# A change to a kernel

A Trainium2 kernel in Tile. Each change is traced through the code before it is run; then its result is given, and at the end why.

## The inputs

From the reference program:

~~~python
D_MODEL = 1024
BATCH = 1
SEQ = 1024
DEPTH = 1
GRID_W = 64
CTX_LEN = 256
CONV_DIM = 512
CONV_WIDTH = 31
MLSTM_HEADS = 4
MLSTM_HEAD_DIM = 128
MLSTM_DIM = MLSTM_HEADS * MLSTM_HEAD_DIM
MIX_DIM = CONV_DIM + MLSTM_DIM
N_GATES = 2 * 2 * MLSTM_HEADS
Q_OFF = 2 * CONV_DIM
K_OFF = Q_OFF + MLSTM_DIM
V_OFF = K_OFF + MLSTM_DIM
O_OFF = V_OFF + MLSTM_DIM
G_OFF = O_OFF + MLSTM_DIM
IN_DIM = G_OFF + N_GATES
K_SCALE = MLSTM_HEAD_DIM ** -0.5
CHUNK = 64
D_FF = 2816
FFN_CONV_WIDTH = 3
N_MOD = 6
EPS = 1e-6
kernel_name = 'hybrid_conformer_mlstm_prefix_block'
_drawn_inputs = setup_inputs
def setup_inputs(seed: int = 0) -> dict:
    key = jax.random.key(seed)
    ks = jax.random.split(key, 20)
    def nrm(k, shape, std):
        return std * jax.random.normal(k, shape, jnp.float32)
    x = nrm(ks[0], (BATCH, SEQ, D_MODEL), 1.0)
    c = nrm(ks[1], (BATCH, D_MODEL), 1.0)
    ctx = nrm(ks[2], (BATCH, CTX_LEN, D_MODEL), 1.0)
    c_ctx = nrm(ks[3], (D_MODEL,), 1.0)
    w_ada = nrm(ks[4], (DEPTH, D_MODEL, N_MOD * D_MODEL), 0.5 * D_MODEL ** -0.5)
    b_ada = nrm(ks[5], (DEPTH, N_MOD * D_MODEL), 0.02)
    norm_g = 1.0 + nrm(ks[6], (DEPTH, 4, D_MODEL), 0.02)
    w_in = nrm(ks[7], (DEPTH, D_MODEL, IN_DIM), D_MODEL ** -0.5)
    f_bias = jnp.linspace(3.0, 6.0, MLSTM_HEADS, dtype=jnp.float32) + nrm(ks[8], (DEPTH, 2, 1, MLSTM_HEADS), 0.1)
    i_bias = nrm(ks[9], (DEPTH, 2, 1, MLSTM_HEADS), 0.1)
    b_gates = jnp.concatenate([i_bias, f_bias], axis=2).reshape(DEPTH, N_GATES)
    conv_w = nrm(ks[10], (DEPTH, CONV_WIDTH, CONV_DIM), CONV_WIDTH ** -0.5)
    conv_b = nrm(ks[11], (DEPTH, CONV_DIM), 0.02)
    conv_ln_g = 1.0 + nrm(ks[12], (DEPTH, CONV_DIM), 0.02)
    conv_ln_b = nrm(ks[13], (DEPTH, CONV_DIM), 0.02)
    mlstm_norm_g = 1.0 + nrm(ks[14], (DEPTH, MLSTM_DIM), 0.02)
    w_out = nrm(ks[15], (DEPTH, MIX_DIM, D_MODEL), MIX_DIM ** -0.5)
    w_up = nrm(ks[16], (DEPTH, D_MODEL, 2 * D_FF), D_MODEL ** -0.5)
    ffn_conv_w = nrm(ks[17], (DEPTH, FFN_CONV_WIDTH, D_FF), FFN_CONV_WIDTH ** -0.5)
    ffn_conv_b = nrm(ks[18], (DEPTH, D_FF), 0.02)
    w_down = nrm(ks[19], (DEPTH, D_FF, D_MODEL), D_FF ** -0.5)
    return {'x': x, 'c': c, 'ctx': ctx, 'c_ctx': c_ctx, 'w_ada': w_ada, 'b_ada': b_ada,
            'norm_g': norm_g, 'w_in': w_in, 'b_gates': b_gates, 'conv_w': conv_w,
            'conv_b': conv_b, 'conv_ln_g': conv_ln_g, 'conv_ln_b': conv_ln_b,
            'mlstm_norm_g': mlstm_norm_g, 'w_out': w_out, 'w_up': w_up,
            'ffn_conv_w': ffn_conv_w, 'ffn_conv_b': ffn_conv_b, 'w_down': w_down}
def setup_inputs(seed=0):
    import zlib
    import numpy as np
    out = dict(_drawn_inputs(seed))
    spreads = {}
    factors = {'norm_g': 3.256,
     'conv_b': 6.336,
     'conv_ln_g': 8.0,
     'conv_ln_b': 8.0,
     'mlstm_norm_g': 8.0,
     'ffn_conv_b': 8.0}
    for name, (base, spread) in spreads.items():
        noise = np.random.default_rng([zlib.crc32(name.encode()), seed]).standard_normal(out[name].shape)
        drawn = base * np.exp(spread * noise) if base else spread * noise
        out[name] = jnp.asarray(drawn.astype(out[name].dtype))
    for name, factor in factors.items():
        out[name] = (out[name] * factor).astype(out[name].dtype)
    return out
~~~

## The kernel

This version passes the check below.

~~~python
from contextlib import ExitStack, contextmanager
import concourse.bass as bass
import concourse.tile as tile
from concourse import mybir
from concourse.masks import make_identity
from concourse._compat import with_exitstack
F32 = mybir.dt.float32
F32R = mybir.dt.float32r
AF = mybir.ActivationFunctionType
ALU = mybir.AluOpType
P = 128
D = 1024
KT = D // P
NX = 1024
NC = 256
DFF = 2816
NFF = DFF // P
HD = 128
NH = 4
EPS = 1e-6
K_SCALE = HD ** -0.5
CW = 31
W = 64
NS = 308
@with_exitstack
def hybrid_block(ctx: ExitStack, tc: tile.TileContext, x, cx, cc, small, gb, w_ada,
                 wblk, wva, wvb, w_out, w_up, w_down, out):
    nc = tc.nc
    act, dve, pool, pe, sp = nc.scalar, nc.vector, nc.gpsimd, nc.tensor, nc.sync
    ctx.enter_context(tc.manual_schedule(engines={mybir.EngineType.SP}))
    const = ctx.enter_context(tc.tile_pool(name="const", bufs=1))
    s16 = ctx.enter_context(tc.tile_pool(name="s16", bufs=6))
    wp = ctx.enter_context(tc.tile_pool(name="wp", bufs=11))
    rawp = ctx.enter_context(tc.tile_pool(name="rawp", bufs=3))
    t4 = ctx.enter_context(tc.tile_pool(name="t4", bufs=10))
    sm = ctx.enter_context(tc.tile_pool(name="sm", bufs=2))
    mm = ctx.enter_context(tc.tile_pool(name="mm", bufs=4, space=bass.MemoryType.PSUM))
    tp = ctx.enter_context(tc.tile_pool(name="tp", bufs=4, space=bass.MemoryType.PSUM))
    dr = ctx.enter_context(tc.tile_pool(name="dr", bufs=1, space=bass.MemoryType.DRAM))
    def S16(dt=F32):
        return s16.tile([P, 4096], dt, tag="s16", name="s16")
    def WT(n=1024, dt=F32R):
        return wp.tile([P, n], dt, tag="w", name="w")
    def RAW(n=1024):
        return rawp.tile([P, n], F32, tag="raw", name="raw")
    def T4(dt=F32, n=1024):
        return t4.tile([P, n], dt, tag="t4", name="t4")
    def MM():
        return mm.tile([P, 512], F32, tag="mm", name="mm")
    def TP():
        return tp.tile([P, 512], F32, tag="tp", name="tp")
    def H2(n=512):
        return sm.tile([P, 512], F32, tag="h2", name="h2", bufs=8)[:, 0:n]
    def SM(n, tag, p=P, dt=F32, bufs=None):
        return sm.tile([p, n], dt, tag=tag, name=tag, bufs=bufs)
    @contextmanager
    def prio(off):
        save = tc.cur_priority
        tc.cur_priority = save + off
        yield
        tc.cur_priority = save
    ident = const.tile([P, P], F32, name="ident")
    make_identity(nc, ident)
    ones = const.tile([P, P], F32, name="ones")
    pool.memset(ones, 1.0)
    eps = const.tile([P, 1], F32, name="eps")
    pool.memset(eps, EPS)
    zero = const.tile([P, 1], F32, name="zero")
    pool.memset(zero, 0.0)
    mhalf = const.tile([P, 4], F32, name="mhalf")
    pool.memset(mhalf, -0.5)
    tri = []
    for d in range(2):
        m = const.tile([P, P], F32, name=f"tri{d}")
        pool.memset(m, 1.0)
        sgn = 1 if d == 0 else -1
        pool.affine_select(out=m, in_=m, pattern=[[sgn, P]], compare_op=ALU.is_ge, fill=0.0,
                           base=0, channel_multiplier=-sgn)
        tri.append(m)
    sml = const.tile([P, NS], F32, name="sml")
    sp.dma_start(sml, small)
    b_ada = sml[:, 0:48].rearrange("p (c k) -> p c k", k=KT)
    norm_g = sml[:, 48:80].rearrange("p (c k) -> p c k", k=KT)
    conv_b, ln_g, ln_b, hn_g = sml[:, 80:84], sml[:, 84:88], sml[:, 88:92], sml[:, 92:96]
    conv_w = sml[:, 96:220].rearrange("p (j t) -> p j t", t=CW)
    fw = sml[:, 220:286].rearrange("p (f t) -> p f t", t=3)
    fb = sml[:, 286:308]
    def split(raw, n=1024, eng=None):
        hi, lo = WT(n), WT(n)
        act.activation(out=hi, in_=raw, func=AF.Copy)
        (eng or pool).tensor_tensor(out=lo, in0=raw, in1=hi.bitcast(F32), op=ALU.subtract)
        return hi, lo
    def rsqrt_pow(out, v, n, tag, scale=1.0):
        w = SM(n, tag + "w")
        dve.tensor_scalar(out=w, in0=v, scalar1=scale, scalar2=EPS, op0=ALU.mult, op1=ALU.add)
        pool.tensor_tensor(out=out, in0=w, in1=mhalf[:, 0:n], op=ALU.pow)
    def run(g):
        for _ in g:
            pass
    def mm_block(o, w, hi, lo, ks=range(KT)):
        for k in ks:
            pe.matmul(o, w[0][:, k], hi[:, k], start=(k == 0), stop=False)
            pe.matmul(o, w[0][:, k], lo[:, k], start=False, stop=False)
            yield
        for k in ks:
            pe.matmul(o, w[1][:, k], hi[:, k], start=False, stop=(k == KT - 1))
            if k % 2:
                yield
    def load_raw(i):
        r = RAW()
        sp.dma_start(r, wblk[i])
        return r
    def split_blk(r, eng=None):
        hi, lo = split(r, eng=eng)
        return hi.rearrange("p (k n) -> p k n", k=8), lo.rearrange("p (k n) -> p k n", k=8)
    def load_blk(i):
        return split_blk(load_raw(i))
    xT = [S16().rearrange("p (k n) -> p k n", n=NX) for _ in range(2)]
    hT = []
    for hf in range(2):
        hi, lo = S16(F32R), S16(F32R)
        hT.append((hi.rearrange("p (k n) -> p k n", k=8), lo.rearrange("p (k n) -> p k n", k=8)))
    ss = SM(8, "ssx")
    rst = SM(8, "rstx")
    xt = {}
    AB = const.tile([P, 4, 8], F32, name="AB")
    mod = const.tile([P, 2, 6, 8], F32, name="mod")
    b1 = const.tile([P, 8], F32, name="b1")
    b4 = const.tile([P, 8], F32, name="b4")
    dve.tensor_scalar(out=b1, in0=b_ada[:, 1], scalar1=1.0, scalar2=None, op0=ALU.add)
    dve.tensor_scalar(out=b4, in0=b_ada[:, 4], scalar1=1.0, scalar2=None, op0=ALU.add)
    def x_load(hf):
        for t in range(4 * hf, 4 * hf + 4):
            xt[t] = T4()
            sp.dma_start(xt[t], x[t * P:(t + 1) * P, :])
    def x_norm(t):
        junk = hT[1][1][:, 2 * (t % 4):2 * (t % 4) + 2, :]
        act.activation(out=junk, in_=xt[t].rearrange("p (k n) -> p k n", k=2), func=AF.Square, accum_out=ss[:, t:t + 1])
        rsqrt_pow(rst[:, t:t + 1], ss[:, t:t + 1], 1, f"x{t % 2}", 1.0 / D)
        dve.tensor_scalar(out=xt[t], in0=xt[t], scalar1=rst[:, t:t + 1], scalar2=None, op0=ALU.mult)
    def x_pair(pr, PS):
        for q in range(4):
            ps = PS()
            for kk in range(2):
                for t in range(2):
                    pe.transpose(ps[:, kk * 256 + t * P:kk * 256 + (t + 1) * P],
                                 xt[2 * pr + t][:, (2 * q + kk) * P:(2 * q + kk + 1) * P], ident)
            dst = xT[q // 2][:, 2 * q % 4:2 * q % 4 + 2, pr * 256:(pr + 1) * 256]
            src = ps.rearrange("p (k n) -> p k n", k=2)
            if q % 2:
                dve.tensor_copy(out=dst, in_=src)
            else:
                act.copy(out=dst, in_=src)
    def silu_rows(dst, w, eng=None):
        sp.dma_start(dst[0:1, :], cc[w:w + 1, :])
        for hf in range(2):
            ps = TP()
            pe.matmul(ps, ones[0:1, :], dst[0:1, hf * 512:(hf + 1) * 512], start=True, stop=True)
            act.activation(out=dst[:, hf * 512:(hf + 1) * 512], in_=ps, func=AF.Silu)
    def mod_sum(r, s, w, ch, k):
        dve.scalar_tensor_tensor(out=r, in0=r, scalar=1.0, in1=s, op0=ALU.mult, op1=ALU.mult,
                                 accum_out=mod[:, w, ch, k:k + 1])
    def scale_shift(w, ch, A, B, g, ks=slice(0, KT)):
        one = b1 if ch == 0 else b4
        dve.tensor_tensor(out=A[:, ks], in0=mod[:, w, ch + 1, ks], in1=one[:, ks], op=ALU.add)
        dve.tensor_tensor(out=A[:, ks], in0=A[:, ks], in1=g[:, ks], op=ALU.mult)
        dve.tensor_tensor(out=B[:, ks], in0=mod[:, w, ch, ks], in1=b_ada[:, ch, ks], op=ALU.add)
    ada_raw = {}
    def mod_load(k):
        for ch in (1, 0):
            a = WT(1024, F32) if k < 2 else T4()
            sp.dma_start(a, w_ada[ch * KT + k])
            ada_raw[k, ch] = a
    def mod_k(k):
        for ch in (1, 0):
            mod_sum(ada_raw[k, ch], sx, 0, ch, k)
        scale_shift(0, 0, AB[:, 0], AB[:, 2], norm_g[:, 0], slice(k, k + 1))
    def mod_apply(k, hf):
        hi, lo = hT[hf]
        tmp = H2()
        src = xT[k // 4][:, k % 4, hf * 512:(hf + 1) * 512]
        if k >= 6 and hf:
            dve.tensor_scalar(out=tmp, in0=src, scalar1=AB[:, 0, k:k + 1], scalar2=AB[:, 2, k:k + 1], op0=ALU.mult,
                              op1=ALU.add)
            dve.tensor_copy(out=hi[:, k, :], in_=tmp)
        else:
            act.activation(out=tmp, in_=src, func=AF.Identity, scale=AB[:, 0, k:k + 1], bias=AB[:, 2, k:k + 1])
            act.activation(out=hi[:, k, :], in_=tmp, func=AF.Copy)
        (dve if k >= 6 and hf else pool).tensor_tensor(out=lo[:, k, :], in0=tmp, in1=hi[:, k, :].bitcast(F32),
                                                       op=ALU.subtract)
    u = {}
    def glu_evac(j, hf, pg, pa):
        sig = H2()
        act.activation(out=sig, in_=pg, func=AF.Sigmoid)
        dve.tensor_tensor(out=u[j][:, hf * 512:(hf + 1) * 512], in0=pa, in1=sig, op=ALU.mult)
    def conv(j):
        uv = u[j].rearrange("p (r c) -> p r c", c=W)
        act.activation(out=accf[:, j], in_=u[j], func=AF.Identity, scale=conv_w[:, j, 15:16],
                       bias=conv_b[:, j:j + 1])
        for t in range(CW):
            o = t - 15
            if o == 0:
                continue
            lo, hi = max(0, -o), min(W, W - o)
            dst = acc[:, j, :, lo:hi]
            dve.scalar_tensor_tensor(out=dst, in0=uv[:, :, lo + o:hi + o], scalar=conv_w[:, j, t:t + 1],
                                     in1=dst, op0=ALU.mult, op1=ALU.add)
    AB2 = const.tile([P, 2, 8], F32, name="AB2")
    Gt = {}
    def ada_stream(jobs):
        for w, ch, done in jobs:
            s = ada_rows(w)
            for k in range(KT):
                r = RAW()
                sp.dma_start(r, w_ada[ch * KT + k])
                mod_sum(r, s, w, ch, k)
                yield
            if done:
                done()
    rows = {}
    def ada_rows(w):
        if w not in rows:
            rows[w] = T4()
            silu_rows(rows[w], w)
        return rows[w]
    def gate_row(ch, g):
        gc = SM(8, "gcl", bufs=1)
        dve.tensor_tensor(out=gc, in0=mod[:, 0, ch], in1=b_ada[:, ch], op=ALU.add)
        dve.tensor_tensor(out=gc, in0=gc, in1=norm_g[:, g], op=ALU.mult)
        dg = RAW()
        for k in range(KT):
            act.mul(out=dg[:, k * P:(k + 1) * P], in_=ident, mul=gc[:, k:k + 1])
        G = SM(1024, "G", bufs=1)
        for hf in range(2):
            cs = slice(hf * 512, (hf + 1) * 512)
            ps = TP()
            pe.matmul(ps, ones, dg[:, cs], start=True, stop=True)
            act.copy(out=G[:, cs], in_=ps)
        Gt[ch] = G
    ada_g = ada_stream(((1, 1, None), (1, 0, lambda: scale_shift(1, 0, AB[:, 1], AB[:, 3], norm_g[:, 0])),
                        (0, 4, None), (0, 3, lambda: scale_shift(0, 3, AB2[:, 0], AB2[:, 1], norm_g[:, 2])),
                        (0, 2, None)))
    def ada_step(n):
        for _ in range(n):
            next(ada_g, None)
    def ctx_prepare():
        nonlocal hcT
        ct = [T4() for _ in range(2)]
        for t in range(2):
            sp.dma_start(ct[t], cx[t * P:(t + 1) * P, :])
        ssc = SM(2, "ssc")
        rsc = SM(2, "rsc")
        for t in range(2):
            junk = RAW()
            act.activation(out=junk, in_=ct[t], func=AF.Square, accum_out=ssc[:, t:t + 1])
        rsqrt_pow(rsc, ssc, 2, "c", 1.0 / D)
        for t in range(2):
            dve.tensor_scalar(out=ct[t], in0=ct[t], scalar1=rsc[:, t:t + 1], scalar2=None, op0=ALU.mult)
        hcT = S16(F32R).rearrange("p (w k n) -> p w k n", w=2, k=8)
        for k2 in range(4):
            ps = TP()
            for kk in range(2):
                for t in range(2):
                    pe.transpose(ps[:, kk * 256 + t * P:kk * 256 + (t + 1) * P],
                                 ct[t][:, (2 * k2 + kk) * P:(2 * k2 + kk + 1) * P], ident)
            tmp = H2()
            for kk in range(2):
                k = 2 * k2 + kk
                dve.tensor_scalar(out=tmp[:, kk * 256:(kk + 1) * 256], in0=ps[:, kk * 256:(kk + 1) * 256],
                                  scalar1=AB[:, 1, k:k + 1], scalar2=AB[:, 3, k:k + 1], op0=ALU.mult, op1=ALU.add)
            hi, lo = hcT[:, 0, 2 * k2:2 * k2 + 2, :], hcT[:, 1, 2 * k2:2 * k2 + 2, :]
            tv = tmp.rearrange("p (k n) -> p k n", k=2)
            act.activation(out=hi, in_=tv, func=AF.Copy)
            dve.tensor_tensor(out=lo, in0=tv, in1=hi.bitcast(F32), op=ALU.subtract)
    hcT = None
    acc = accf = None
    def load_pair(j):
        raws = load_raw(2 * j), load_raw(2 * j + 1)
        return split_blk(raws[0]), split_blk(raws[1])
    def v_split(pas):
        n = 256 + 16 * pas
        wv = wvb if pas else wva
        pieces = []
        for (k0, k1) in ((0, 3), (3, 6), (6, 8)) if pas else ((0, 4), (4, 8)):
            r = RAW()
            c = (k1 - k0) * n
            sp.dma_start(r[:, 0:c], wv[:, k0 * n:k1 * n])
            hi, lo = WT(), WT()
            act.activation(out=hi[:, 0:c], in_=r[:, 0:c], func=AF.Copy)
            pool.tensor_tensor(out=lo[:, 0:c], in0=r[:, 0:c], in1=hi[:, 0:c].bitcast(F32), op=ALU.subtract)
            for k in range(k0, k1):
                s = slice((k - k0) * n, (k - k0 + 1) * n)
                pieces.append((hi[:, s], lo[:, s]))
        return pieces
    def glu0(j, k, hfs=(0, 1)):
        for hf in hfs:
            hi, lo = hT[hf]
            for q in range(2):
                run(mm_block(ps0[j, hf][q], wg[j][q], hi, lo, (k,)))
    ET = mybir.EngineType
    wg = {}
    ps0 = {}
    with tc.manual_schedule(engines={ET.SP}):
        sx = SM(1024, "G", bufs=1)
        rows[0] = sx
        silu_rows(sx, 0)
        x_load(0)
        mod_load(0)
        raws = load_raw(0), load_raw(1)
        x_load(1)
        x_norm(0)
        x_norm(1)
        x_pair(0, TP)
        x_norm(2)
        x_norm(3)
        x_pair(1, MM)
        mod_k(0)
        wg[0] = split_blk(raws[0], dve), split_blk(raws[1], dve)
        mod_apply(0, 0)
        raws = load_raw(2), load_raw(3)
        x_norm(4)
        x_norm(5)
        x_pair(2, TP)
        for hf in range(2):
            ps0[0, hf] = MM(), MM()
        glu0(0, 0, (0,))
        x_norm(6)
        x_norm(7)
        x_pair(3, TP)
        for k in range(1, KT):
            mod_load(k)
        mod_apply(0, 1)
        glu0(0, 0, (1,))
        wg[1] = split_blk(raws[0], dve), split_blk(raws[1], dve)
        for hf in range(2):
            ps0[1, hf] = TP(), TP()
        for k in range(1, KT):
            mod_k(k)
            mod_apply(k, 0)
            mod_apply(k, 1)
            glu0(0, k)
            if k == 1:
                glu0(1, 0)
            glu0(1, k)
        nxt_w = load_pair(2)
    for j in range(2):
        u[j] = T4()
        for hf in range(2):
            glu_evac(j, hf, *ps0[j, hf])
    acc = S16().rearrange("p (j r c) -> p j r c", j=4, c=W)
    accf = acc.rearrange("p j r c -> p j (r c)")
    vw = None
    with prio(100000):
        conv(0)
        conv(1)
    for j in range(2, 4):
        (wgl, wa), nxt_w = nxt_w, None
        if j < 3:
            nxt_w = load_pair(j + 1)
        else:
            vw = v_split(1)
        ada_step(8)
        u[j] = T4()
        for hf in range(2):
            hi, lo = hT[hf]
            pg, pa = MM(), MM()
            for q, w in ((pg, wgl), (pa, wa)):
                run(mm_block(q, w, hi, lo))
            glu_evac(j, hf, pg, pa)
        with prio(100000):
            conv(j)
    vx = {}
    vc = T4(F32, 8 * 129).rearrange("p (c h n) -> p c h n", c=2, h=NH)
    pool.memset(vc[:, :, :, 128:129], 1.0)
    gIF = H2(320).rearrange("p (y n) -> p y n", y=2)
    pool.memset(gIF, 0.0)
    gt = H2()
    gx = gt[:, 0:256].rearrange("p (y n) -> p y n", y=2)
    sp.dma_start(gx, gb.partition_broadcast(P))
    def gcols(t):
        st = 72 if t < 2 else 62
        return gIF[:, :, t:t + 2 * st].rearrange("p y (d e) -> p y d e", d=2)[:, :, :, 0:31:10]
    def gcol(d, h, c):
        return h * 10 + 2 + c if d == 0 else 64 + h * 10 + (c if c >= 0 else 10 + c)
    def hslice(t):
        if t < 2:
            return hcT[:, 0, :, t * P:(t + 1) * P], hcT[:, 1, :, t * P:(t + 1) * P]
        t -= 2
        hi, lo = hT[t // 4]
        s = slice((t % 4) * P, (t % 4 + 1) * P)
        return hi[:, :, s], lo[:, :, s]
    def vpass(pas, pieces):
        n = 256 + 16 * pas
        for h in (2 * pas, 2 * pas + 1):
            if h in vx:
                continue
            vx[h] = WT(8 * 129, F32).rearrange("p (c n) -> p c n", n=129)
            pool.memset(vx[h][:, :, 128:129], 1.0)
        for i, t in enumerate((2, 3, 4, 5, 6, 7, 8, 9, 0, 1)):
            if pas and i == 5:
                ctx_prepare()
            hi, lo = hslice(t)
            ps = MM()
            for k in range(KT):
                yield
                w = pieces[k]
                o = ps[:, 0:n]
                pe.matmul(o, hi[:, k], w[0], start=(k == 0), stop=False)
                pe.matmul(o, hi[:, k], w[1], start=False, stop=False)
                pe.matmul(o, lo[:, k], w[0], start=False, stop=(k == KT - 1))
            for h2 in range(2):
                h = 2 * pas + h2
                dst = vc[:, t, h, 0:128] if t < 2 else vx[h][:, t - 2, 0:128]
                act.copy(out=dst, in_=ps[:, h2 * 128:(h2 + 1) * 128])
            if pas:
                gv = ps[:, 256:272].rearrange("p (d y h) -> p d y h", d=2, y=2)
                dve.tensor_copy(out=gcols(t), in_=gv.rearrange("p d y h -> p y d h"))
    Rd = dr.tile([2, 40, P], F32, name="Rd")
    G128 = lambda n: const.tile([P, P], F32, name=n)
    ccol, ecol, wcol, thr, dec = (G128(n) for n in ("ccol", "ecol", "wcol", "thr", "dec"))
    def gates():
        gt2 = H2()
        dve.tensor_tensor(out=gx, in0=gIF[:, :, 0:P], in1=gx, op=ALU.add)
        gi, xf = gx[:, 0], gx[:, 1]
        ax = gt[:, 256:384]
        act.activation(out=ax, in_=xf, func=AF.Abs)
        act.activation(out=ax, in_=ax, func=AF.Exp, scale=-1.0)
        u1 = gt[:, 384:512]
        dve.tensor_scalar(out=u1, in0=ax, scalar1=1.0, scalar2=None, op0=ALU.add)
        dve.scalar_tensor_tensor(out=ax, in0=u1, scalar=-1.0, in1=ax, op0=ALU.add, op1=ALU.subtract)
        act.activation(out=u1, in_=u1, func=AF.Ln)
        dve.scalar_tensor_tensor(out=xf, in0=xf, scalar=0.0, in1=ax, op0=ALU.min, op1=ALU.add)
        dve.tensor_tensor(out=xf, in0=xf, in1=u1, op=ALU.subtract)
        yield
        yield
        ps = TP()
        for d in range(2):
            pe.matmul(ps[:, d * 64:(d + 1) * 64], tri[d], xf[:, d * 64:(d + 1) * 64], start=True, stop=True)
        pe.matmul(ps[0:1, 128:256], ones[:, 0:1], xf, start=True, stop=True)
        for d in range(2):
            dve.tensor_scalar(out=tri[d], in0=tri[d], scalar1=2e30, scalar2=-1e30, op0=ALU.mult, op1=ALU.add)
        bS = ax
        dve.tensor_copy(out=bS, in_=ps[:, 0:P])
        row = H2()[0:1, :]
        bl, ml, mo, mi = (row[:, n * P:(n + 1) * P] for n in range(4))
        dve.tensor_copy(out=bl, in_=ps[0:1, P:2 * P])
        dve.tensor_tensor(out=ccol, in0=gi, in1=bS, op=ALU.subtract)
        yield
        ps = TP()
        pe.transpose(ps[:, 0:P], ccol, ident)
        cT = u1
        dve.tensor_copy(out=cT, in_=ps[:, 0:P])
        M = gt2[:, 0:P]
        pool.memset(M, 0.0)
        dve.tensor_tensor_scan(out=M[0:40], data0=cT[0:40], data1=cT[0:40], initial=-3e38, op0=ALU.max, op1=ALU.max)
        dve.tensor_tensor_scan(out=M[64:104][:, ::-1], data0=cT[64:104][:, ::-1], data1=cT[64:104][:, ::-1],
                               initial=-3e38, op0=ALU.max, op1=ALU.max)
        sc = SM(4, "gsc", bufs=1)
        def last(dst, src):
            dve.tensor_copy(out=dst[0:64], in_=src[0:64, 127:128])
            dve.tensor_copy(out=dst[64:128], in_=src[64:128, 0:1])
        last(sc[:, 0:1], M)
        yield
        pe.transpose(ps[0:1, P:2 * P], sc[:, 0:1], ident)
        dve.tensor_copy(out=ml, in_=ps[0:1, P:2 * P])
        dve.memset(row[:, 2 * P:4 * P], 0.0)
        for h in range(NH):
            a = slice(h * 10, h * 10 + 10)
            dve.tensor_tensor_scan(out=mo[:, a], data0=ml[:, a], data1=bl[:, a], initial=0.0, op0=ALU.max, op1=ALU.add)
            a = slice(64 + h * 10, 64 + h * 10 + 10)
            dve.tensor_tensor_scan(out=mo[:, a][:, ::-1], data0=ml[:, a][:, ::-1], data1=bl[:, a][:, ::-1],
                                   initial=0.0, op0=ALU.max, op1=ALU.add)
        hc = lambda r, o: r[:, o:o + 40].rearrange("p (h c) -> p h c", h=NH)
        dve.tensor_copy(out=hc(mi, 0)[:, :, 1:10], in_=hc(mo, 0)[:, :, 0:9])
        dve.tensor_copy(out=hc(mi, 64)[:, :, 0:9], in_=hc(mo, 64)[:, :, 1:10])
        yield
        ps = TP()
        pe.matmul(ps[:, 0:1], mi, ones[0:1, 0:1], start=True, stop=True)
        mic = sc[:, 1:2]
        dve.tensor_copy(out=mic, in_=ps[:, 0:1])
        R, Wr = M, gt2[:, P:2 * P]
        dve.tensor_scalar(out=R, in0=M, scalar1=mic, scalar2=-1.0, op0=ALU.max, op1=ALU.mult)
        last(sc[:, 2:3], R)
        act.activation(out=Wr, in_=R, func=AF.Exp, bias=mic)
        eT = cT
        act.activation(out=eT, in_=cT, func=AF.Exp, bias=sc[:, 2:3])
        for d in range(2):
            sp.dma_start(Rd[d], R[64 * d:64 * d + 40])
        last(sc[:, 3:4], Wr)
        db = gi
        dve.tensor_copy(out=db, in_=sc[:, 3:4].to_broadcast((P, P)))
        pe.transpose(ps[:, 0:P], Wr, ident)
        pe.transpose(ps[:, P:2 * P], eT, ident)
        pe.transpose(ps[:, 2 * P:3 * P], R, ident)
        pe.matmul(ps[:, 3 * P:4 * P], db, ident, start=True, stop=True)
        dve.tensor_copy(out=wcol, in_=ps[:, 0:P])
        dve.tensor_copy(out=ecol, in_=ps[:, P:2 * P])
        dve.tensor_tensor(out=thr, in0=ps[:, 2 * P:3 * P], in1=bS, op=ALU.subtract)
        act.activation(out=thr, in_=thr, func=AF.Exp)
        dve.tensor_copy(out=dec, in_=ps[:, 3 * P:4 * P])
    def weave(a, b, ra, rb):
        live = [True, True]
        while live[0] or live[1]:
            for i, (g, r) in enumerate(((a, ra), (b, rb))):
                for _ in range(r):
                    if live[i] and next(g, StopIteration) is StopIteration:
                        live[i] = False
    ada_step(3)
    for _ in vpass(1, vw):
        pass
    vw = v_split(0)
    ada_step(3)
    for h in range(2):
        vx[h] = WT(8 * 129, F32).rearrange("p (c n) -> p c n", n=129)
        pool.memset(vx[h][:, :, 128:129], 1.0)
    order = [8, 12, 9, 10, 11, 13, 14, 15, 16, 17, 18, 19]
    ahead = {8: load_blk(8)}
    weave(vpass(0, vw), gates(), 12, 1)
    def proj(i, evac):
        w = ahead.pop(i)
        n = order.index(i) + 1
        if n < len(order):
            ahead[order[n]] = load_blk(order[n])
        ada_step(3)
        for hf in range(2):
            hi, lo = hT[hf]
            ps = MM()
            yield from mm_block(ps, w, hi, lo)
            evac(hf, ps)
        return w
    kT = [T4() for _ in range(NH)]
    C0 = WT(8 * 129, F32).rearrange("p (h d n) -> p h d n", h=NH, d=2)
    kTc = {}
    def project_k(h):
        def ek(hf, ps):
            act.activation(out=kT[h][:, hf * 512:(hf + 1) * 512], in_=ps, func=AF.Copy, scale=K_SCALE)
        w = yield from proj(8 + h, ek)
        ps = MM()
        yield from mm_block(ps[:, 0:256], w, hcT[:, 0], hcT[:, 1])
        kTc[h] = H2(256)
        act.activation(out=kTc[h], in_=ps[:, 0:256], func=AF.Copy, scale=K_SCALE)
    def upd(kw, v, cprev, decay, dst):
        ps = TP()
        pe.matmul(ps[:, 0:129], kw, v, start=True, stop=True)
        if cprev is None:
            dve.tensor_copy(out=dst, in_=ps[:, 0:129])
        else:
            dve.scalar_tensor_tensor(out=dst, in0=cprev, scalar=decay, in1=ps[:, 0:129], op0=ALU.mult, op1=ALU.add)
    def kscaled(src, n, t0, d, h):
        kw = H2(n * P)
        dve.tensor_tensor(out=kw.rearrange("p (t e) -> p t e", t=n), in0=src.rearrange("p (t e) -> p t e", t=n),
                          in1=ecol[:, gcol(d, h, t0):gcol(d, h, t0) + n].unsqueeze(2).to_broadcast((P, n, P)),
                          op=ALU.mult)
        return kw
    def ctx_state(h):
        ps = TP()
        for t in range(2):
            pe.transpose(ps[:, t * P:(t + 1) * P], kTc[h][:, t * P:(t + 1) * P], ident)
            yield
        for d, (a, b) in ((0, (0, 1)), (1, (1, 0))):
            kw = kscaled(ps[:, 0:256], 2, -2, d, h)
            yield
            upd(kw[:, a * P:(a + 1) * P], vc[:, a, h, :], None, None, C0[:, h, d])
            yield
            upd(kw[:, b * P:(b + 1) * P], vc[:, b, h, :], C0[:, h, d], dec[:, gcol(d, h, b - 2):gcol(d, h, b - 2) + 1], C0[:, h, d])
    def project_q(h):
        qT = T4()
        def eq(hf, ps):
            act.copy(out=qT[:, hf * 512:(hf + 1) * 512], in_=ps)
        yield from proj(12 + h, eq)
        qs[h] = qT
    def mlstm_head(h):
        qT = qs[h]
        Dt = []
        for d in range(2):
            r = T4()
            r0 = h * 10 + 2 * (1 - d)
            sp.dma_start(r.rearrange("p (c n) -> p c n", n=P), Rd[d, r0:r0 + 8, :].partition_broadcast(P))
            for c in range(8):
                s = slice(c * P, (c + 1) * P)
                dve.scalar_tensor_tensor(out=r[:, s], in0=r[:, s], scalar=ccol[:, gcol(d, h, c):gcol(d, h, c) + 1],
                                         in1=tri[d], op0=ALU.add, op1=ALU.min)
            act.activation(out=r, in_=r, func=AF.Exp)
            Dt.append(r)
        kw = {}
        for g in range(2):
            ps = TP()
            for t in range(4):
                pe.transpose(ps[:, t * P:(t + 1) * P], kT[h][:, (4 * g + t) * P:(4 * g + t + 1) * P], ident)
                yield
            for d in range(2):
                kw[d, g] = kscaled(ps, 4, 4 * g, d, h)
        Cs = [WT(8 * 129, F32).rearrange("p (c d n) -> p c d n", c=4, d=2) for _ in range(2)]
        def centry(d, c):
            return Cs[c // 4][:, c % 4, d]
        act.copy(out=centry(0, 0), in_=C0[:, h, 0])
        act.copy(out=centry(1, 7), in_=C0[:, h, 1])
        for i in range(7):
            for d in range(2):
                c = i if d == 0 else 7 - i
                nx = c + 1 if d == 0 else c - 1
                upd(kw[d, c // 4][:, (c % 4) * P:(c % 4 + 1) * P], vx[h][:, c, :], centry(d, c),
                    dec[:, gcol(d, h, c):gcol(d, h, c) + 1], centry(d, nx))
                yield
        st = SM(48, "st").rearrange("p (c s) -> p c s", s=6)
        mv = SM(16, "mv").rearrange("p (c s) -> p c s", s=2)
        for g in range(2):
            hh = H2().rearrange("p (c n) -> p c n", n=P)
            s_ps = TP()
            for t in range(4):
                s = slice((4 * g + t) * P, (4 * g + t + 1) * P)
                pe.matmul(s_ps[:, t * P:(t + 1) * P], kT[h][:, s], qT[:, s], start=True, stop=True)
                yield
            for d in range(2):
                p = Dt[d][:, g * 512:(g + 1) * 512]
                dve.tensor_tensor(out=p, in0=s_ps, in1=p, op=ALU.mult)
            for t in range(4):
                if t == 2 and pend and hn is not None:
                    yield from tails()
                c = 4 * g + t
                cs = slice(c * P, (c + 1) * P)
                pv, pc = TP(), TP()
                nv = pv[:, 0:258].rearrange("p (d n) -> p d n", d=2)
                nc_ = pc[:, 0:258].rearrange("p (d n) -> p d n", d=2)
                pe.matmul(pc[:, 0:258], qT[:, cs], Cs[c // 4][:, c % 4].rearrange("p d n -> p (d n)"),
                          start=True, stop=True)
                yield
                for d in range(2):
                    pe.matmul(nv[:, d], Dt[d][:, cs], vx[h][:, c, :], start=True, stop=True)
                    yield
                gc = gcol(0, h, c)
                gs = slice(gc, gc + 63, 62)
                dn = SM(4, "dn")
                rr, rw = dn[:, 0:2], dn[:, 2:4]
                one = lambda v: v[:, :, 128:129].rearrange("p d o -> p (d o)")
                dve.tensor_tensor(out=rr, in0=one(nc_), in1=wcol[:, gs], op=ALU.mult)
                dve.tensor_tensor(out=rr, in0=one(nv), in1=rr, op=ALU.add)
                dve.scalar_tensor_tensor(out=rw, in0=rr, scalar=-1.0, in1=rr, op0=ALU.mult, op1=ALU.max)
                dve.tensor_tensor(out=rr, in0=rw, in1=thr[:, gs], op=ALU.max)
                dve.reciprocal(out=rr, in_=rr)
                dve.tensor_tensor(out=rw, in0=rr, in1=wcol[:, gs], op=ALU.mult)
                act.mul(out=hh[:, t], in_=nv[:, 0, 0:128], mul=rr[:, 0:1])
                for src, w in ((nv[:, 1], rr[:, 1:2]), (nc_[:, 0], rw[:, 0:1]), (nc_[:, 1], rw[:, 1:2])):
                    dve.scalar_tensor_tensor(out=hh[:, t], in0=src[:, 0:128], scalar=w, in1=hh[:, t],
                                             op0=ALU.mult, op1=ALU.add)
                dve.bn_stats(out=st[:, c], in_=hh[:, t])
                dve.bn_aggr(out=mv[:, c], in_=st[:, c])
            pend.append((h, g, hh, mv))
    def head_tail(h, g, hh, mv):
        rs = SM(4, "hrs")
        rsqrt_pow(rs, mv[:, 4 * g:4 * g + 4, 1], 4, "h")
        ps = TP()
        for t in range(4):
            dve.tensor_scalar(out=hh[:, t], in0=hh[:, t], scalar1=mv[:, 4 * g + t, 0:1], scalar2=rs[:, t:t + 1],
                              op0=ALU.subtract, op1=ALU.mult)
        for t in range(4):
            yield
            pe.transpose(ps[:, t * P:(t + 1) * P], hh[:, t], ident)
        dst = hn[:, h, g * 512:(g + 1) * 512]
        if (h, g) in sigs:
            dve.scalar_tensor_tensor(out=dst, in0=ps, scalar=hn_g[:, h:h + 1], in1=sigs[h, g], op0=ALU.mult,
                                     op1=ALU.mult)
        else:
            act.mul(out=dst, in_=ps, mul=hn_g[:, h:h + 1])
            hn_done.add((h, g))
    def tails():
        while pend:
            yield from head_tail(*pend.pop(0))
    hn = None
    pend, sigs, hn_done = [], {}, set()
    def project_o(j):
        def eo(hf, ps):
            sg = H2()
            act.activation(out=sg, in_=ps, func=AF.Sigmoid)
            if (j, hf) in hn_done:
                d = hn[:, j, hf * 512:(hf + 1) * 512]
                dve.tensor_tensor(out=d, in0=d, in1=sg, op=ALU.mult)
            else:
                sigs[j, hf] = sg
        yield from proj(16 + j, eo)
    uf = accf
    def conv_norm():
        for hf in range(2):
            xh = [T4().rearrange("p (t n) -> p t n", n=512) for _ in range(2)]
            mv = SM(8, "cmv").rearrange("p (t s) -> p t s", s=2)
            st = SM(24, "cst").rearrange("p (t s) -> p t s", s=6)
            for t in range(4):
                ps = TP()
                tok = slice((4 * hf + t) * P, (4 * hf + t + 1) * P)
                for j in range(4):
                    pe.transpose(ps[:, j * P:(j + 1) * P], uf[:, j, tok], ident)
                    yield
                dve.bn_stats(out=st[:, t], in_=ps)
                dve.bn_aggr(out=mv[:, t], in_=st[:, t])
                dve.tensor_scalar(out=xh[t // 2][:, t % 2], in0=ps, scalar1=mv[:, t, 0:1], scalar2=None,
                                  op0=ALU.subtract)
            rs = SM(4, "crs")
            rsqrt_pow(rs, mv[:, :, 1], 4, "h")
            for t in range(4):
                dve.tensor_scalar(out=xh[t // 2][:, t % 2], in0=xh[t // 2][:, t % 2], scalar1=rs[:, t:t + 1],
                                  scalar2=None, op0=ALU.mult)
            for j in range(4):
                ps = TP()
                for t in range(4):
                    pe.transpose(ps[:, t * P:(t + 1) * P], xh[t // 2][:, t % 2, j * P:(j + 1) * P], ident)
                    yield
                act.activation(out=uf[:, j, hf * 512:(hf + 1) * 512], in_=ps, func=AF.Silu,
                               scale=ln_g[:, j:j + 1], bias=ln_b[:, j:j + 1])
        conv_done.append(True)
    qs = {}
    conv_done = []
    def seq(*gens):
        for g in gens:
            yield from g
    def ctx_states(*hs):
        for h in hs:
            while h not in kTc:
                yield
            for _ in range(8):
                yield
            yield from ctx_state(h)
    def heads(*hs):
        for h in hs:
            while h not in qs:
                yield
            yield from mlstm_head(h)
            if h == 2:
                yield from conv_norm()
    mix = []
    wo = {0: [], 1: []}
    wo_ps = {}
    x1d = dr.tile([NX, D], F32, name="x1d")
    ssy = const.tile([P, 8, 2], F32, name="ssy")
    def mix_split(ks):
        for hf in range(2):
            if len(mix) < 2:
                mix.append(tuple(S16(F32R).rearrange("p (k n) -> p k n", k=8) for _ in range(2)))
            hi, lo = mix[hf]
            s = slice(hf * 512, (hf + 1) * 512)
            for k in ks:
                src = uf[:, k, s] if k < 4 else hn[:, k - 4, s]
                act.activation(out=hi[:, k], in_=src, func=AF.Copy)
                dve.tensor_tensor(out=lo[:, k], in0=src, in1=hi[:, k].bitcast(F32), op=ALU.subtract)
    def wo_load(c, kk):
        r = RAW()
        sp.dma_start(r.rearrange("p (k n) -> p k n", k=2),
                     w_out[2 * kk * P:(2 * kk + 2) * P, c * 512:(c + 1) * 512].rearrange("(k p) n -> p k n", p=P))
        hi, lo = split(r, eng=dve)
        for k in range(2):
            wo[c].append((hi[:, k * 512:(k + 1) * 512], lo[:, k * 512:(k + 1) * 512]))
    def wo_mm(ps, t, c, k):
        hi, lo = mix[t // 4]
        s = slice((t % 4) * P, (t % 4 + 1) * P)
        w = wo[c][k]
        pe.matmul(ps, hi[:, k, s], w[0], start=(k == 0), stop=False)
        pe.matmul(ps, hi[:, k, s], w[1], start=False, stop=False)
        pe.matmul(ps, lo[:, k, s], w[0], start=False, stop=(k == KT - 1))
    def wo_conv():
        while not conv_done:
            yield
        wo_load(0, 0)
        mix_split(range(4))
        wo_load(0, 1)
        for t in range(4):
            wo_ps[t] = MM()
        for k in range(4):
            for t in range(4):
                wo_mm(wo_ps[t], t, 0, k)
                yield
    run(project_k(0))
    weave(project_q(0), ctx_states(0), 3, 2)
    weave(seq(project_k(1), project_k(2), project_k(3)), seq(heads(0), ctx_states(1, 2, 3)), 3, 2)
    hn = S16().rearrange("p (h n) -> p h n", h=NH)
    weave(seq(*(project_q(h) for h in range(1, NH)), *(project_o(j) for j in range(NH)), wo_conv()),
          seq(heads(1, 2, 3), tails()), 3, 5)
    ada_step(100)
    gate_row(2, 1)
    for kk in (2, 3):
        wo_load(0, kk)
    mix_split(range(4, 8))
    y0 = [T4().rearrange("p (t n) -> p t n", n=512) for _ in range(4)]
    for t in range(8):
        if t < 4:
            ps = wo_ps[t]
        else:
            ps = MM()
        for k in range(4 if t < 4 else 0, KT):
            wo_mm(ps, t, 0, k)
        dve.tensor_tensor(out=y0[t // 2][:, t % 2], in0=ps, in1=Gt[2][:, 0:512], op=ALU.mult)
        junk = H2()
        act.activation(out=junk, in_=ps, func=AF.Square, accum_out=ssy[:, t, 0:1])
    for kk in range(4):
        wo_load(1, kk)
    h2T = {}
    xh = {}
    def out_tile(t):
        xr = T4()
        sp.dma_start(xr, x[t * P:(t + 1) * P, :])
        ps = MM()
        for k in range(KT):
            wo_mm(ps, t, 1, k)
            yield
        yg = H2()
        act.activation(out=yg, in_=ps, func=AF.Square, accum_out=ssy[:, t, 1:2])
        s1 = SM(1, "s1")
        dve.tensor_tensor(out=s1, in0=ssy[:, t, 0:1], in1=ssy[:, t, 1:2], op=ALU.add)
        r1 = SM(1, "r1")
        rsqrt_pow(r1, s1, 1, "y", 1.0 / D)
        dve.tensor_tensor(out=yg, in0=ps, in1=Gt[2][:, 512:1024], op=ALU.mult)
        x1 = T4()
        dve.scalar_tensor_tensor(out=x1[:, 0:512], in0=y0[t // 2][:, t % 2], scalar=r1, in1=xr[:, 0:512],
                                 op0=ALU.mult, op1=ALU.add)
        dve.scalar_tensor_tensor(out=x1[:, 512:1024], in0=yg, scalar=r1, in1=xr[:, 512:1024],
                                 op0=ALU.mult, op1=ALU.add)
        sp.dma_start(x1d[t * P:(t + 1) * P, :], x1)
        s2 = SM(1, "s2")
        act.activation(out=xr, in_=x1, func=AF.Square, accum_out=s2)
        r2 = SM(1, "r2")
        rsqrt_pow(r2, s2, 1, "z", 1.0 / D)
        dve.tensor_scalar(out=xr, in0=x1, scalar1=r2, scalar2=None, op0=ALU.mult)
        xh[t] = xr
    def h2_half(hf):
        hi = S16(F32R).rearrange("p (k n) -> p k n", k=8)
        lo = S16(F32R).rearrange("p (k n) -> p k n", k=8)
        h2T[hf] = (hi, lo)
        for k in range(KT):
            ps = TP()
            for t in range(4):
                pe.transpose(ps[:, t * P:(t + 1) * P], xh[4 * hf + t][:, k * P:(k + 1) * P], ident)
            yield
            tmp = H2()
            act.activation(out=tmp, in_=ps, func=AF.Identity, scale=AB2[:, 0, k:k + 1], bias=AB2[:, 1, k:k + 1])
            dve.tensor_copy(out=hi[:, k], in_=tmp)
            dve.tensor_tensor(out=lo[:, k], in0=tmp, in1=hi[:, k].bitcast(F32), op=ALU.subtract)
    cuts = [0, 2, 4, 7, 10, 13, 16, 19, 22]
    groups = [list(range(a, b)) for a, b in zip(cuts, cuts[1:])]
    zt = {}
    wt = {}
    def up_raw(f):
        raws = [RAW() for _ in range(2)]
        for q in range(2):
            sp.dma_start(raws[q], w_up[2 * f + q])
        return raws
    def up_load(f, raws=None, engs=(None, None)):
        ws = []
        for q, r in enumerate(raws or up_raw(f)):
            hi, lo = split(r, eng=engs[q])
            ws.append((hi.rearrange("p (k n) -> p k n", k=8), lo.rearrange("p (k n) -> p k n", k=8)))
        wt[f] = ws
    def up_half(f, hf):
        if f not in zt:
            zt[f] = (T4(F32R), T4(F32R))
        hi, lo = h2T[hf]
        pg, pv = MM(), MM()
        for q, ps in ((0, pg), (1, pv)):
            w = wt[f][q]
            yield from mm_block(ps, w, hi, lo)
        g = H2()
        act.activation(out=g, in_=pg, func=AF.Identity, scale=fw[:, f, 1:2], bias=fb[:, f:f + 1])
        g3, p3 = g.rearrange("p (r c) -> p r c", c=W), pg.rearrange("p (r c) -> p r c", c=W)
        dve.scalar_tensor_tensor(out=g3[:, :, 1:W], in0=p3[:, :, 0:W - 1], scalar=fw[:, f, 0:1],
                                 in1=g3[:, :, 1:W], op0=ALU.mult, op1=ALU.add)
        dve.scalar_tensor_tensor(out=g3[:, :, 0:W - 1], in0=p3[:, :, 1:W], scalar=fw[:, f, 2:3],
                                 in1=g3[:, :, 0:W - 1], op0=ALU.mult, op1=ALU.add)
        act.activation(out=g, in_=g, func=AF.Silu)
        dve.tensor_tensor(out=g, in0=pv, in1=g, op=ALU.mult)
        s = slice(hf * 512, (hf + 1) * 512)
        zh, zl = zt[f]
        act.activation(out=zh[:, s], in_=g, func=AF.Copy)
        dve.tensor_tensor(out=zl[:, s], in0=g, in1=zh[:, s].bitcast(F32), op=ALU.subtract)
    def load_down(grp, c):
        wd = []
        for i in range(0, len(grp), 2):
            nn = min(2, len(grp) - i)
            r = RAW()
            f0 = grp[i]
            sp.dma_start(r[:, 0:nn * 512].rearrange("p (k n) -> p k n", k=nn),
                         w_down[f0 * P:(f0 + nn) * P, c * 512:(c + 1) * 512].rearrange("(k p) n -> p k n", p=P))
            hi, lo = WT(), WT()
            act.activation(out=hi[:, 0:nn * 512], in_=r[:, 0:nn * 512], func=AF.Copy)
            pool.tensor_tensor(out=lo[:, 0:nn * 512], in0=r[:, 0:nn * 512], in1=hi[:, 0:nn * 512].bitcast(F32),
                               op=ALU.subtract)
            for k in range(nn):
                wd.append((hi[:, k * 512:(k + 1) * 512], lo[:, k * 512:(k + 1) * 512]))
        return wd
    def down_mm(grp, wd, t):
        ps = TP()
        s = slice(t * P, (t + 1) * P)
        for i, f in enumerate(grp):
            zh, zl = zt[f]
            pe.matmul(ps, zh[:, s], wd[i][0], start=(i == 0), stop=False)
            pe.matmul(ps, zh[:, s], wd[i][1], start=False, stop=False)
            pe.matmul(ps, zl[:, s], wd[i][0], start=False, stop=(i == len(grp) - 1))
        return ps
    def down(gi):
        grp = groups[gi]
        if gi < len(groups) - 1:
            for c in range(2):
                wd = load_down(grp, c)
                for t in range(8):
                    ps = down_mm(grp, wd, t)
                    y = yacc[t // 4][:, t % 4, c * 512:(c + 1) * 512]
                    if gi == 0:
                        dve.tensor_copy(out=y, in_=ps)
                    else:
                        dve.tensor_tensor(out=y, in0=ps, in1=y, op=ALU.add)
            return
        wds = [load_down(grp, c) for c in range(2)]
        x1s = [S16().rearrange("p (t n) -> p t n", t=4) for _ in range(2)]
        for b in range(2):
            sp.dma_start(x1s[b], x1d[b * 512:(b + 1) * 512, :].rearrange("(t p) n -> p t n", p=P))
        for t in range(8):
            ya = yacc[t // 4][:, t % 4]
            s2 = SM(2, "s2f")
            for c in range(2):
                ps = down_mm(grp, wds[c], t)
                y = ya[:, c * 512:(c + 1) * 512]
                dve.tensor_tensor(out=y, in0=ps, in1=y, op=ALU.add)
                junk = H2()
                act.activation(out=junk, in_=y, func=AF.Square, accum_out=s2[:, c:c + 1])
                dve.tensor_tensor(out=y, in0=y, in1=Gt[5][:, c * 512:(c + 1) * 512], op=ALU.mult)
            s1 = SM(1, "s1")
            dve.tensor_tensor(out=s1, in0=s2[:, 0:1], in1=s2[:, 1:2], op=ALU.add)
            r = SM(1, "r1")
            rsqrt_pow(r, s1, 1, "y", 1.0 / D)
            for c in range(2):
                cs = slice(c * 512, (c + 1) * 512)
                dve.scalar_tensor_tensor(out=ya[:, cs], in0=ya[:, cs], scalar=r, in1=x1s[t // 4][:, t % 4, cs],
                                         op0=ALU.mult, op1=ALU.add)
                sp.dma_start(out[0, t * P:(t + 1) * P, cs], ya[:, cs])
    for t in range(6):
        if t == 2:
            raws = up_raw(0)
        run(out_tile(t))
    up_load(0, raws, (None, dve))
    weave(seq(out_tile(6), out_tile(7)), h2_half(0), 2, 1)
    up_load(1)
    run(up_half(0, 0))
    weave(up_half(1, 0), h2_half(1), 3, 1)
    yacc = [S16().rearrange("p (t n) -> p t n", t=4) for _ in range(2)]
    run(up_half(0, 1))
    run(up_half(1, 1))
    nxt = 2
    del rows[0]
    ada_g = ada_stream(((0, 5, lambda: gate_row(5, 3)),))
    for gi, grp in enumerate(groups):
        upto = min(grp[-1] + 2, NFF)
        while nxt < upto:
            up_load(nxt)
            ada_step(3)
            for hf in range(2):
                run(up_half(nxt, hf))
            nxt += 1
        down(gi)
_OUTS = [((1, 1024, 1024), 'float32')]
def layout(inputs):
    import numpy as np
    g = {k: np.asarray(v) for k, v in inputs.items()}
    c8 = lambda v: np.asarray(v).reshape(-1, P).T
    blk = lambda w: np.ascontiguousarray(w.reshape(KT, P, -1).transpose(1, 0, 2)).reshape(P, -1)
    x = g['x'].reshape(NX, D)
    cx = g['ctx'].reshape(NC, D)
    w_in = g['w_in'][0]
    sm = np.zeros((P, NS), x.dtype)
    sm[:, 0:48] = c8(g['b_ada'][0])
    sm[:, 48:80] = c8(g['norm_g'][0])
    sm[:, 80:84] = c8(g['conv_b'][0])
    sm[:, 84:88] = c8(g['conv_ln_g'][0])
    sm[:, 88:92] = c8(g['conv_ln_b'][0])
    sm[:, 92:96] = c8(g['mlstm_norm_g'][0])
    sm[:, 96:220] = g['conv_w'][0].reshape(CW, 4, P).transpose(2, 1, 0).reshape(P, -1)
    sm[:, 220:286] = g['ffn_conv_w'][0].reshape(3, NFF, P).transpose(2, 1, 0).reshape(P, -1)
    sm[:, 286:308] = c8(g['ffn_conv_b'][0])
    cc = np.stack([g['c'][0], g['c_ctx']])
    bg = g['b_gates'][0].reshape(2, 2, NH)
    w_ada = np.ascontiguousarray(g['w_ada'][0].T).reshape(48, P, D)
    gb = np.zeros((2, P), x.dtype)
    gb[1] = 30.0
    for d in range(2):
        for y in range(2):
            gb[y, 64 * d:64 * d + 40] = np.repeat(bg[d, y], 10)
    offs = []
    for j in range(4):
        offs += [512 + j * P, j * P]
    for h in range(4):
        offs += [1536 + h * P]
    for h in range(4):
        offs += [1024 + h * P]
    for j in range(4):
        offs += [2560 + j * P]
    wblk = np.stack([blk(w_in[:, o:o + P]) for o in offs])
    wva = blk(w_in[:, 2048:2304])
    wvb = blk(np.concatenate([w_in[:, 2304:2560], w_in[:, 3072:3088]], axis=1))
    wu = g['w_up'][0]
    w_up = np.stack([blk(wu[:, q * DFF + f * P:q * DFF + (f + 1) * P]) for f in range(NFF) for q in (1, 0)])
    return {'x': x, 'cx': cx, 'cc': cc, 'small': sm, 'gb': gb, 'w_ada': w_ada,
            'wblk': wblk, 'wva': wva, 'wvb': wvb, 'w_out': g['w_out'][0], 'w_up': w_up, 'w_down': g['w_down'][0]}
def kernel(**inputs):
    import numpy as _np
    import concourse.bacc as _bacc
    import concourse.tile as _tile
    from concourse import mybir as _mybir
    from concourse.bass_utils import run_bass_kernel_spmd as _run
    nc = _bacc.Bacc("TRN2", target_bir_lowering=False, num_devices=1, dynamic_dma_scratch_size=2048)
    arrays, args = {}, []
    for name, a in layout(inputs).items():
        a = _np.ascontiguousarray(a)
        arrays[f"in_{name}_dram"] = a
        args.append(nc.dram_tensor(f"in_{name}_dram", a.shape, _mybir.dt.from_np(a.dtype), kind="ExternalInput").ap())
    for i, (shape, dtype) in enumerate(_OUTS):
        dt = _mybir.dt.from_np(_np.dtype(dtype))
        args.append(nc.dram_tensor(f"out_{i}_dram", shape, dt, kind="ExternalOutput").ap())
    with _tile.TileContext(nc) as tc:
        hybrid_block(tc, *args)
    r = _run(nc, [arrays], core_ids=[0])
    got = tuple(r.results[0][f"out_{i}_dram"] for i in range(len(_OUTS)))
    return got[0]
~~~

## The check

Each version is built for the chip and then run in the instruction-level simulator with its race detector on. The run must end, and the outputs must be finite and agree with the reference within bounds. A version can fail by a data race, a semaphore race, a deadlock, NaN or inf, wrong values, a read of memory that it has not written, or a refusal by the build. The simulator fills memory that was never written with NaN and refuses most reads of bytes that still belong to an earlier tile. Tile gives a tile its slot at its first write; tiles of one tag take their slots in the order in which the code first writes them, while other ready work may be reordered; a deadlock over slots is found when the kernel is built. The race detector takes semaphore waits and drains, with what follows from them, as order. Queue order serves between TensorE's matmuls and transposes, except in the row-tile case below; on another engine it does not order a compute instruction's write after an earlier compute instruction's read, whatever the distance. It also counts as data races, when nothing orders them, two engines on one PSUM bank and 32-partition quadrant, reads included; two matmuls from different row tiles of one tiling mode into one bank and quadrant; and two Pool instructions in which different Q7 cores both read or both write the same 16 partitions, the cores being counted from each operand's start partition. A wait on an engine's compute instruction covers its earlier compute instructions. Most reads of SBUF or PSUM bytes last written under another tensor's name are refused, padding included.

## Change 1, to the kernel above

~~~diff
--- before.py
+++ after.py
@@ -343,6 +343,7 @@
                 glu0(1, 0)
             glu0(1, k)
         nxt_w = load_pair(2)
+    ada_step(16)
     for j in range(2):
         u[j] = T4()
         for hf in range(2):
@@ -359,7 +360,6 @@
             nxt_w = load_pair(j + 1)
         else:
             vw = v_split(1)
-        ada_step(8)
         u[j] = T4()
         for hf in range(2):
             hi, lo = hT[hf]
@@ -505,11 +505,9 @@
                 for _ in range(r):
                     if live[i] and next(g, StopIteration) is StopIteration:
                         live[i] = False
-    ada_step(3)
     for _ in vpass(1, vw):
         pass
     vw = v_split(0)
-    ada_step(3)
     for h in range(2):
         vx[h] = WT(8 * 129, F32).rearrange("p (c n) -> p c n", n=129)
         pool.memset(vx[h][:, :, 128:129], 1.0)
@@ -521,7 +519,7 @@
         n = order.index(i) + 1
         if n < len(order):
             ahead[order[n]] = load_blk(order[n])
-        ada_step(3)
+        ada_step(2)
         for hf in range(2):
             hi, lo = hT[hf]
             ps = MM()
~~~

### Trace

1. The hunks in order.
   - After `nxt_w = load_pair(2)`, `ada_step(16)` is added ahead of the four `glu_evac` calls. It touches tags `t4`, `raw`, `tp`, and `mod`.
   - In the `j` loop, `ada_step(8)` is removed (two trips, 16 steps).
   - Around `vpass(1, vw)`, both `ada_step(3)` calls are removed.
   - In `proj`, `ada_step(3)` becomes `ada_step(2)`. It touches `raw`, `mod`, `AB`, `AB2`.

2. Hunk 1, slots. The first `next` calls `ada_rows(1)`, so `rows[1] = T4()`, then `silu_rows`, which takes two `TP()` tiles. All four `tp` slots are held by `ps0[1, hf] = TP(), TP()`, and their readers, `glu_evac(1, 0)` and `glu_evac(1, 1)`, now stand later in the code. Can this lock? The silu matmul needs a `tp` slot. That slot is freed by the Sigmoid read of `pg` and the multiply read of `pa`. These need an `h2` slot and `u[j]`, a `t4` tile.

3. Order within `t4`: `rows[1]` is first written by `sp.dma_start(dst[0:1, :], ...)`, then `u[0]`, then `u[1]`. The DMA needs no `tp` tile. The earlier `t4` tiles (`xt`, `ada_raw` for k of 2 to 7) have their last readers in `x_pair` and `mod_k`, all ahead of the hunk, so they drain. `silu_rows` takes no `h2`. ScalarE and VectorE are not under manual order, so the ready evacuations can go before the waiting Silu and `mod_sum`.

4. SP is under manual order. It issues the `rows[1]` row and then up to three `RAW()` loads before it waits for a `mod_sum`. No evacuation of `ps0` waits on a DMA behind those loads. The chain is evacuation, `tp` slot, silu matmul, `mod_sum`, `raw` slot: acyclic. The deadlock question closes here.

5. Data of the early steps: `silu_rows(rows[1], 1)` writes the `c_ctx` row to partition 0 by DMA, then all 128 partitions through `ones[0:1, :]`. Each `mod_sum` writes `mod[:, 1, ch, k]` from a loaded `r` and the full row. Every operand of the moved work has a writer before it.

6. Counting the generator by hand. In `ada_stream`, each trip loads, sums, then meets `yield`. `if done: done()` sits after the k loop.
   - `next` 1: job (1, 1), k = 0.
   - `next` 8: job (1, 1), k = 7, stopped at the yield.
   - `next` 9: leaves the loop, done is None, starts job (1, 0), k = 0.
   - `next` 16: job (1, 0), k = 7, stopped at the yield.
   - `next` 17: leaves the loop, runs `scale_shift(1, 0, AB[:, 1], AB[:, 3], norm_g[:, 0])`, then starts job (0, 4).

   So 16 steps fill `mod[:, 1, 1]` and `mod[:, 1, 0]`, yet the completion callback has not been called.

7. Before the change, the loop gave 16 and the first `ada_step(3)` gave steps 17 to 19 ahead of `vpass(1, vw)`. Afterwards no `ada_step` lies between the added 16 and `vpass(1, vw)`. Is `AB[:, 1]` read before step 17? `vpass(1)` at `if pas and i == 5:` calls `ctx_prepare()`. There, `dve.tensor_scalar(... scalar1=AB[:, 1, k:k + 1], scalar2=AB[:, 3, k:k + 1] ...)` runs for k = 0 through 7.

8. Is there another writer of these columns? `AB` is a const tile with no memset. `mod_k(k)` calls `scale_shift(0, 0, AB[:, 0], AB[:, 2], ...)`, covering planes 0 and 2 only. Planes 1 and 3 come from the callback alone, which now first happens at the `ada_step(2)` in `proj(8)`, traced after the whole `vpass(1)`. The read precedes that write in the code, so Tile orders the write behind it as write-after-read; the scheduler cannot rescue it. All 16 pointer scalars are unwritten bytes, NaN in the simulator, feeding `tmp` and `hcT`.

9. Remaining counts: twelve `proj` calls at 2 give 24, and 16 + 24 = 40, the five jobs of eight. The callback of job (0, 3) runs at step 33. `ada_step(100)` exhausts the stream, and `gate_row(2, 1)` then finds `mod[:, 0, 2]` full. `AB2` is read only in `h2_half`, later. Nothing further breaks.

10. Forecast. The slot rearrangement in hunk 1 should build. The certain fault, on every schedule, is `ctx_prepare` reading `AB[:, 1]` and `AB[:, 3]` one generator step before their writer is emitted. The first thing met is the read of never-written SBUF; NaN in the context path is its consequence and the nearest alternative label.

Verdict before the run: it reads memory that it has not written, or goes out of bounds (chance of passing: 2 in 100).

### Result

The version read memory that it had not written, or went out of bounds.

~~~text
RuntimeError: Attempt to read data for sbuf tensor AB_112 (id: 22) accessed memory that's uninitialized
~~~

## Trying a fix

Steps 6 to 8 found this fault. The message names `AB`, printed as `AB_112`, id 22. Its planes 1 and 3 await `next` 17, while `ada_step(16)` stops one short. A repair can supply that step before `vpass(1, vw)`; extending the gathered call keeps the move.

~~~diff
--- before.py
+++ after.py
@@ -344,5 +344,5 @@
             glu0(1, k)
         nxt_w = load_pair(2)
-    ada_step(16)
+    ada_step(17)
     for j in range(2):
         u[j] = T4()
~~~

Step 17 calls `scale_shift` for planes 1 and 3 after all 16 sums, ahead of `ctx_prepare`. It then takes one more `raw` tile and sums with `sx`, which is already written, so no `t4` or `tp` tile is added. The total becomes 17 + 24 = 41 calls for 40 yields; the surplus is harmless. Callback (0, 3) comes at step 33, before `h2_half`. The remaining risk is a hidden slot or race fault, which looks small since the 16-step version built. Chance of passing: 93 in 100.

The patched version passed the check.

The run confirms that no reader meets unwritten `AB` columns any longer and that one more `raw` tile fits; it does not cover a chip, where the patched version was not run. The patch cures the fault. It brings the `scale_shift` of planes 1 and 3, and one load and one sum of job (0, 4), ahead of the `glu_evac` calls and gives up no part of the change. An `ada_step(1)` just before `vpass(1, vw)`, untried, would also supply the missing step.

## Why change 1 failed

The rule comes from the code. `ada_stream` calls `done()` only after its k loop, so a generator stopped at the last `yield` of a job has not run that job's callback; only the following `next` does. A count that is an exact multiple of the job length therefore fills the sums and leaves the callback out.

Before the change, the `ada_step(3)` ahead of `vpass(1, vw)` supplied the missing step in time. A chip would be harmed too (not run): the context normalisation would take stale SBUF bytes as scale and shift, since Tile orders dependencies in code order and places the later write behind the read.

The trace in hindsight. The forecast was right. Step 6 decided it, with steps 7 and 8 placing the reader and ruling out another writer. The counts of step 9 hold for the failing version.

The result settles the doubt of steps 2 to 4: the build found no slot deadlock, since the run reached a memory read. The trace named no second fault, and the runs showed none. The patched version keeps the moved steps at the same place, with one more among them, so that slot arrangement also holds there.

To carry over. When calls that advance a generator are moved or their counts are changed, count which `next` runs the code after the last `yield`, and compare it with the first reader of what that code writes.
